# A change to a kernel

A Trainium2 kernel in raw Bass. Each change is traced through the code before it is run; then its result is given, and at the end why.

## The inputs

From the reference program:

~~~python
D_MODEL = 1024
BATCH = 1
SEQ = 256
DEPTH = 1
GRID_W = 64
CTX_LEN = 256
N_MIXERS = 2
N_HEADS = 16
HEAD_DIM = D_MODEL // N_HEADS
NA_MAX_ROWS = 8
NA_COLS = 16
POOL_SIZES = (2, 4, 8, 16)
N_POOL_GROUPS = len(POOL_SIZES)
POOL_GROUP_DIM = D_MODEL // N_POOL_GROUPS
N_EXPERTS = 32
TOP_K = 4
D_EXPERT = D_MODEL
SWIGLU_LIMIT = 7.0
SWIGLU_ALPHA = 1.702
RMS_EPS = 1e-6
N_ATTN_LAYERS = (DEPTH + N_MIXERS - 1) // N_MIXERS
N_POOL_LAYERS = DEPTH // N_MIXERS
kernel_name = 'hybrid_natten_pool_moe_dit'
_drawn_inputs = setup_inputs
def setup_inputs(seed: int = 0) -> dict:
    key = jax.random.key(seed)
    ks = jax.random.split(key, 20)
    f32 = jnp.float32
    D = D_MODEL
    nrm = lambda k, shape, s: jax.random.normal(k, shape, f32) * s
    return {
        'x': nrm(ks[0], (BATCH, SEQ, D), 1.0),
        'c': nrm(ks[1], (BATCH, D), 1.0),
        'ctx': nrm(ks[2], (BATCH, CTX_LEN, D), 1.0),
        'c_ctx': nrm(ks[3], (D,), 1.0),
        'ada_w': nrm(ks[4], (DEPTH, D, 6 * D), 0.5 * D ** -0.5),
        'ada_b': nrm(ks[5], (DEPTH, 6 * D), 0.02),
        'norm_g': 1.0 + nrm(ks[6], (DEPTH, 4, D), 0.05),
        'na_w_qkv': nrm(ks[7], (N_ATTN_LAYERS, D, 3 * D), D ** -0.5),
        'na_w_o': nrm(ks[8], (N_ATTN_LAYERS, D, D), D ** -0.5),
        'na_rpb': nrm(ks[9], (N_ATTN_LAYERS, N_HEADS, 2 * NA_MAX_ROWS - 1, 2 * NA_COLS - 1), 0.1),
        'pool_w': nrm(ks[10], (N_POOL_LAYERS, N_POOL_GROUPS, POOL_GROUP_DIM, POOL_GROUP_DIM), POOL_GROUP_DIM ** -0.5),
        'pool_b': nrm(ks[11], (N_POOL_LAYERS, N_POOL_GROUPS, POOL_GROUP_DIM), 0.02),
        'pool_scale': 1.0 + nrm(ks[12], (N_POOL_LAYERS, D), 0.1),
        'moe_w_router': nrm(ks[13], (DEPTH, D, N_EXPERTS), D ** -0.5),
        'moe_b_router': nrm(ks[14], (DEPTH, N_EXPERTS), 0.01),
        'moe_w_up': nrm(ks[15], (DEPTH, N_EXPERTS, D, 2 * D_EXPERT), D ** -0.5),
        'moe_b_up': nrm(ks[16], (DEPTH, N_EXPERTS, 2 * D_EXPERT), 0.02),
        'moe_w_down': nrm(ks[17], (DEPTH, N_EXPERTS, D_EXPERT, D), D_EXPERT ** -0.5),
        'moe_b_down': nrm(ks[18], (DEPTH, N_EXPERTS, D), 0.02),
    }
def setup_inputs(seed=0):
    import zlib
    import numpy as np
    out = dict(_drawn_inputs(seed))
    spreads = {}
    factors = {'na_rpb': 4.332, 'moe_b_up': 8.0, 'moe_b_down': 8.0, 'moe_b_router': 2.778}
    for name, (base, spread) in spreads.items():
        noise = np.random.default_rng([zlib.crc32(name.encode()), seed]).standard_normal(out[name].shape)
        drawn = base * np.exp(spread * noise) if base else spread * noise
        out[name] = __import__('jax').numpy.asarray(drawn.astype(out[name].dtype))
    for name, factor in factors.items():
        out[name] = (out[name] * factor).astype(out[name].dtype)
    return out
~~~

## The kernel

This version passes the check below. Parts that the changes do not touch are left out, as marked.

~~~python
from contextlib import ExitStack
import concourse.bass as bass
import numpy as np
from concourse import mybir
from concourse.alu_op_type import AluOpType as ALU
F32 = mybir.dt.float32
F32R = mybir.dt.float32r
BF16 = mybir.dt.bfloat16
I32 = mybir.dt.int32
ACT = mybir.ActivationFunctionType
AX = mybir.AxisListType
P = 128
D = 1024
TOK = 256
CTX = 256
KC = D // P
# ... lines 17 to 19 left out
E, TOPK = 32, 4
SLOTS = 64
TWICE = (6, 14, 22)
HALVES = (2, 4, 9, 11, 17, 19, 26, 28)
HALF_SLOTS = SLOTS // 2
SMALL_SHARE = TOK * TOPK * len(HALVES) // (E - 2)
MAX_EXTRA = SMALL_SHARE // (HALF_SLOTS + 1) + (TOK * TOPK - SMALL_SHARE) // (SLOTS + 1) + 1
# ... lines 27 to 35 left out
HALF = 512
RING = 12
ADA0, KK, VV, ADA1, WO = 0, 12, 16, 20, 28
EXP = ADA1 + 4
# ... lines 40 to 51 left out
def build(nc, x, c, ctx_in, c_ctx, ada_w, ada_b, norm_g, w_qkv, w_o, rpb, w_router, b_router,
          w_up, b_up, w_down, b_down, out):
    with ExitStack() as st:
# ... lines 55 to 59 left out
        def sem(name):
            return st.enter_context(nc.semaphore(name))
        pair = [st.enter_context(nc.psum_tensor(f"pair{i}", [P, 2, HALF], F32)) for i in range(4)]
        bank = [pair[i // 2][:, i % 2, :] for i in range(8)]
# ... lines 64 to 66 left out
        tokens = sb("tokens", [P, 4, D])
        extra = sb("extra", [P, 3 * D])
# ... lines 69 to 81 left out
        h2 = q_mem[:, :].rearrange("p (t d) -> p t d", t=2)
        v_round = also("v_round", [P, 4 * D])
        v_mem = sb("v_mem", [P, 4 * D])
# ... lines 85 to 102 left out
        late_high = also("late_high", [P, 4 * D])
        late = sb("late", [P, 4 * D])
        for i in range(4):
            mod_high.append(also("mod_high", [P, D]) if i == 3 else late_high[:, D * i:D * i + D])
            mod.append(sb("mod", [P, D]) if i == 3 else late[:, D * i:D * i + D])
        gate1, shift2, scale2, gate2 = mod
        h_high = [m.rearrange("p (k t) -> p k t", k=2) for m in (mod_high[0], mod_high[1], mod_high[2], mod_high[3][:, :])]
        probs = [extra[:, 512 * i:512 * i + 512] for i in range(4)]
        mod_rows = [extra[:, 2048 + HALF * g:2048 + HALF * g + HALF] for g in range(2)]
        gain_high = late_high[:, 3 * D:4 * D]
        adab = sb("adab", [P, 2, HALF])
# ... lines 114 to 121 left out
        small = pT_mem[:, 0:12 * E].rearrange("p (i e) -> p i e", e=E)
        pick = pT_mem[:, 384:512].rearrange("p (t s) -> p t s", t=2)
# ... lines 124 to 127 left out
        ones = sb("ones", [P, P])
        before = sb("before", [P, P])
        pmod = sb("pmod", [P, 1])
        slot_no = sb("slot_no", [P, 2, SLOTS])
# ... lines 132 to 143 left out
        rstd = sb("rstd", [P, 8, 2])
# ... lines 145 to 150 left out
        xe = hT_mem[:, 0:HALF]
# ... lines 152 to 155 left out
        rank_e, gate_e2 = small[:, 6:8, :], small[:, 4:6, :]
# ... lines 157 to 165 left out
        bsel = tables[0:3 * E, 640:640 + SLOTS // 2].bitcast(BF16)
        gate_slot = sb("gate_slot", [P, 1])
        zeros = sb("zeros", [1, P + HALF], BF16)
# ... lines 169 to 179 left out
        ring_free = sem("ring_free")
# ... lines 181 to 198 left out
        ssq_ready, ms_ready, rstd_ready = sem("ssq_ready"), sem("ms_ready"), sem("rstd_ready")
        mod_ready, tr_done, tr_act = sem("mod_ready"), sem("tr_done"), sem("tr_act")
        proj_done, proj_act, proj_dve = sem("proj_done"), sem("proj_act"), sem("proj_dve")
        bias_ready, bias_used = sem("bias_ready"), sem("bias_used")
        s_done, max_ready, exp_ready = sem("s_done"), sem("max_ready"), sem("exp_ready")
        sum_inv, prob_ready, pT_done, pT_ready = sem("sum_inv"), sem("prob_ready"), sem("pT_done"), sem("pT_ready")
        o_done, o_ready = sem("o_done"), sem("o_ready")
        wo_done, x1_ready, h2_ready = sem("wo_done"), sem("x1_ready"), sem("h2_ready")
        in_rows, colsT_done, wr_ready, logit0_done, logit0_ready = sem("in_rows"), sem("colsT_done"), sem("wr_ready"), sem("logit0_done"), sem("logit0_ready")
        x1T_done, x1T_ready, logit_done = sem("x1T_done"), sem("x1T_ready"), sem("logit_done")
# ... lines 209 to 214 stand in the diff
        owner_ready, rT_done, rT_ready, tables_done = sem("owner_ready"), sem("rT_done"), sem("rT_ready"), sem("tables_done")
        tables_ready, rank_ready, bsel_ready, bup_split = sem("tables_ready"), sem("rank_ready"), sem("bsel_ready"), sem("bup_split")
        xe_ready, xeT_done = sem("xe_ready"), sem("xeT_done")
        pick_ready, comb_ready = sem("pick_ready"), sem("comb_ready")
        gather_done, xT_ready, combT_done, combT_ready = sem("gather_done"), sem("xT_ready"), sem("combT_done"), sem("combT_ready")
        glu_done, glu_ready, lin_ready = sem("glu_done"), sem("glu_ready"), sem("lin_ready")
        sig_ready, pre_ready, act_ready = sem("sig_ready"), sem("pre_ready"), sem("act_ready")
        aT_low, aT_high, aT_dve, aT_act = sem("aT_low"), sem("aT_high"), sem("aT_dve"), sem("aT_act")
        y_ready, y_split, slot_gates = sem("y_ready"), sem("y_split"), sem("slot_gates")
        lin_done, y_done = sem("lin_done"), sem("y_done")
# ... lines 225 to 234 left out
        def tiles(b):
            rows = HALF_SLOTS if isinstance(b, int) and b < FIXED and PLACE_OF[b] in HALVES else SLOTS
            return P // rows, rows, D * rows // P
        def place_in_ring(q):
            return q - (q > OUTSIDE)
        def outside_columns(k, n):
            if k < 2:
                return hT_mem[:, 2048 + D * k + HALF * n:2048 + D * k + HALF * n + HALF]
            if k == 2:
                return bdown_mem[:, HALF * n:HALF * n + HALF]
            return hT_mem[:, HALF:2 * HALF] if n == 0 else v_mem[:, 3072:3584]
# ... lines 246 to 267 left out
        def step_columns(s):
            return slot_of(step_chunk(s)), slice(D * (s % 2), D * (s % 2) + D)
# ... lines 270 to 279 left out
        def two_rows(b):
            return by_row(q_mem[:, HALF * b:HALF * b + HALF])
# ... lines 282 to 287 left out
        def wpair(n, i):
            return ring[:, slot_of(n + i // 2), D * (i % 2):D * (i % 2) + D]
        def load_bias(eng, h):
            s = h % BIAS_SLOTS
            for half in range(2):
                first = (h * RPB_ROWS + 5 - half) * RPB_COLS + 15 - (GRID_W - 1)
                src = bass.AP(rpb.tensor, first, [[1, GRID_W], [RPB_COLS, BIAS_ROWS], [1, GRID_W]])
                dst = bias[64 * half:64 * half + 64, s, :]
# ... lines 296 to 308 left out
        def _(sp):
# ... lines 310 to 313 left out
            def source(n):
                if n in QQ:
                    return qkv_2k[QQ.index(n), :, :, 0:D]
                if n < VV:
                    return qkv_2k[n - KK, :, :, D:2 * D]
                if n < ADA1:
                    half, k4 = (n - VV) // 2, (n - VV) % 2
                    return qkv_4k[k4, :, :, 2 * D + HALF * half:2 * D + HALF * half + HALF]
# ... lines 322 to 326 left out
            def load_modulation(x, i):
                n = ADA0_CHUNKS[x][i]
                rows = ada_w[0].rearrange("(i k p) n -> i p k n", p=P, k=4)[i]
                for kind in range(2):
                    c0 = D * kind + TOK * x
                    sp.dma_start(wpair(n, kind).rearrange("p (k c) -> p k c", k=4), rows[:, :, c0:c0 + TOK]).then_inc(slot_in[n % RING], 16)
            def load(n):
# ... lines 334 to 336 left out
                elif n >= RING:
                    sp.wait_ge(ring_free, n - RING + 1)
# ... lines 339 to 364 left out
            def load_expert(e, p, chunks=range(PER)):
                for j in chunks:
                    q = PER * p + j
                    sp.wait_ge(ring_free, EXP + q - BUFS + (0 if q <= OUTSIDE + BUFS else 1))
                    sp.wait_ge(expert_in[j], 16 * p - (16 if j == OUTSIDE else 0))
                    load_chunk(e, j, p)
            def spread(g):
                sp.wait_ge(mod_rows_ready, g + 1)
                for j in range(4):
                    row = mod[2 * g + j // 2][:, HALF * (j % 2):HALF * (j % 2) + HALF]
# ... lines 375 to 380 left out
            def load_outside(pieces):
                rows = down_4k[0, 1].rearrange("p (k n) -> p k n", k=4)
                for k in pieces:
                    for n in range(1 if k < 3 else 2):
                        c = slice(HALF * n, HALF * n + HALF) if k == 3 else slice(0, D)
                        home = (hT_mem[:, 2048 + D * k:2048 + D * k + D] if k < 2 else bdown_mem if k == 2
# ... lines 387 to 410 left out
            load_chunk(0, 4, 0)
            for g in range(2):
                sp.wait_ge(in_mod[g], 256)
            sp.wait_ge(in_rows, 64)
            load_outside((2,))
            sp.wait_ge(bup_split, 1)
            sp.wait_ge(expert_in[0], 16)
            load_chunk(SECOND, 0, 1)
            for j in range(1, 3):
                sp.wait_ge(ring_free, ADA1 + 2 * j)
                sp.wait_ge(expert_in[j], 16)
# ... lines 422 to 428 stand in the diff
            sp.wait_ge(tables_ready, 1)
            for p in range(2, FIXED_PLACES):
                b = PLACE_OF.index(p)
                load_expert(sp.value_load(whose_i[0:1, b:b + 1], min_val=0, max_val=E - 1), p)
                if p == 2:
                    sp.wait_ge(outside_in, 5 * 16)
                    sp.wait_ge(ring_free, EXP + PER)
                    sp.dma_start(bdown, b_down[0]).then_inc(in_bdown, 16)
            last_block = number_of_blocks(sp)
            with sp.Fori(FIXED, last_block) as b:
                e = sp.value_load(whose_i[0:1, bass.ds(b, 1)], min_val=0, max_val=E - 1)
                for j in range(PER - 1):
                    sp.wait_ge(ring_free, b * PER + (EXP + PER * (FIXED_PLACES - FIXED - 1) + j + 1))
# ... lines 442 to 444 left out
                    for half, landed in enumerate((expert_in[j], last_up_in)):
                        n = slice(2 * D * half, 2 * D * half + 2 * D)
                        rows = up_2k[bass.ds(e, 1), j].rearrange("a p n -> (a p) n")
                        sp.dma_start(expert_chunk(FIXED_PLACES, j)[:, n], rows[:, n]).then_inc(landed, 16)
                sp.wait_ge(ring_free, b * PER + (EXP + PER * (FIXED_PLACES - FIXED - 1) + PER))
                for half, landed in enumerate((expert_in[PER - 1], last_in)):
                    n = slice(2 * D * half, 2 * D * half + 2 * D)
                    rows = down_4k[bass.ds(e, 1), 1].rearrange("a p n -> (a p) n")
                    sp.dma_start(expert_chunk(FIXED_PLACES, PER - 1)[:, n], rows[:, n]).then_inc(landed, 16)
            for t in range(2):
                for i in range(2):
                    h = slice(HALF * i, HALF * i + HALF)
# ... lines 457 to 460 left out
        def _(pool):
            g = nc.gpsimd
            n = 0
            g.memset(ones[:, :], 1.0).then_inc(pool_step, 1)
# ... lines 465 to 467 left out
            g.iota(slot_no[:, :, :], [[0, 2], [1, SLOTS]], base=1, channel_multiplier=0,
# ... lines 469 to 480 left out
            g.affine_select(out=before[:, :], in_=ones[:, :], compare_op=ALU.is_gt, fill=0.0, base=0,
                            pattern=[[1, P]], channel_multiplier=-1).then_inc(consts, 1)
            def powers(k, cols):
                pool.wait_ge(ms_ready, k + 1)
                g.tensor_tensor(rstd[:, k, 0:cols], ms[:, k, 0:cols], neghalf[:, 0:1].to_broadcast([P, cols]),
                                ALU.pow).then_inc(rstd_ready, 1)
            pool.wait_ge(adab_zero, 1)
            b0 = ada_b[0][0:2 * D].rearrange("(s x j n) -> s j x n", s=2, x=4, j=2)
# ... lines 489 to 494 left out
            pool.wait_ge(rstd_ready, 1)
# ... lines 496 to 503 left out
            g.tensor_scalar(qcol[:, :], qcol[:, :], -float(WIN // 2), 0.0, ALU.add, ALU.max).then_inc(pool_step, 1)
            pool.wait_ge(pool_step, 6)
            g.tensor_scalar(qcol[:, :], qcol[:, :], float(GRID_W - WIN), 0.0, ALU.min, ALU.add).then_inc(pool_step, 1)
# ... lines 507 to 512 left out
            g.tensor_tensor(wmask[:, :], wtmp[:, 0, :], wtmp[:, 1, :], ALU.add).then_inc(pool_step, 1)
# ... lines 514 to 522 left out
            for g_, j, i in ((0, 0, 1), (0, 1, 1), (1, 0, 2), (1, 1, 2), (1, 2, 3), (1, 3, 3)):
                h = slice(HALF * (j % 2), HALF * (j % 2) + HALF)
                pool.dma_start(gain_rows[32 * j:32 * j + 32, g_, :],
                               norm_g[0][i:i + 1, h].to_broadcast([32, HALF])).then_inc(in_gain, 16)
            def mask_bias(h):
# ... lines 528 to 530 left out
                g.tensor_tensor(rows8, rows8, wmask[:, :].unsqueeze(1).to_broadcast([P, BIAS_ROWS, GRID_W]),
                                ALU.add).then_inc(bias_ready, 1)
# ... lines 533 to 546 left out
        def _(sc):
# ... lines 548 to 552 left out
            def squares(t):
                s.activation(kT_mem[:, D * t:D * t + D], tokens[:, t, :], ACT.Square,
                             accum_out=ssq[:, t:t + 1]).then_inc(ssq_ready, 1)
# ... lines 556 to 580 left out
            s.activation(v_mem[:, :], ones[:, 0:1].to_broadcast([P, 4 * D]), ACT.Copy, scale=0.0).then_inc(v_zero, 1)
            sc.wait_ge(v_zero, 1)
            sc.dma_start(v_mem[0:1, :], ada_b[0][2 * D:6 * D].rearrange("(a n) -> a n", a=1)).then_inc(in_adab_rest, 16)
# ... lines 584 to 603 left out
            def take_projections(first):
                for i in range(first, first + (8 if first < 16 else 4), 2):
# ... lines 606 to 608 left out
                    else:
                        h = slice(HALF * ((i - 16) // 4), HALF * ((i - 16) // 4) + HALF)
# ... lines 611 to 643 left out
            def take_exp_gate(t):
                sc.wait_ge(exp_gate_in, t + 1)
                s.activation(small[:, 8 + t, :], small[:, t, :], ACT.Exp, bias=nmax[:, 0, t:t + 1]).then_inc(exp_gate, 1)
            def take_x1T(t, half):
                i = 2 * t + half
                sc.wait_ge(x1T_done, i + 1)
                s.activation(x1T[:, 4 * half:4 * half + 4, P * t:P * t + P], bank[i][:, :].rearrange("p (k t) -> p k t", k=4),
                             ACT.Copy).then_inc(x1T_ready, 1)
# ... lines 652 to 656 left out
            for t in range(2):
                if t == 1:
                    sc.wait_ge(ssq_ready, 7)
                for i in range(2):
                    if (t, i) != (1, 1):
                        sc.wait_ge(wo_done, 2 * t + i + 1)
                    else:
                        sc.wait_ge(ring_free, EXP)
                    s.activation(junk[:, HALF * i:HALF * i + HALF], bank[4 + 2 * t + i][:, :], ACT.Square,
                                 accum_out=ssq2[:, t, i:i + 1]).then_inc(ssq_ready, 1)
                if t == 1:
# ... lines 668 to 678 stand in the diff
            def take_xe(b):
                sc.wait_ge(gather_done, b + 1)
                s.activation(xe, bank[3][:, :], ACT.Copy).then_inc(xe_ready, 1)
            def take_xT(b):
                sc.wait_ge(xeT_done, b + 1)
                s.activation(xT, bank[3][:, :].rearrange("p (j s) -> p j s", j=4), ACT.Copy).then_inc(xT_ready, 1)
            take_xe(0)
            sc.wait_ge(gT_done, 1)
            s.activation(gT, bank[7][0:E, 0:TOK], ACT.Copy).then_inc(gT_ready, 1)
            take_xT(0)
# ... lines 689 to 717 left out
            for t in range(2):
# ... lines 719 to 722 left out
                sc.wait_ge(ssq_ready, 10 + t)
                s.activation(junk, carried_rows if t == 0 else acc[:, t, :], ACT.Square,
                             accum_out=ssq4[:, t:t + 1]).then_inc(ssq_ready, 1)
        @block.vector
        def _(ve):
            d = nc.vector
            steps = [0]
            def step(ins):
                ins.then_inc(dve_step, 1)
                steps[0] += 1
                ve.wait_ge(dve_step, steps[0])
# ... lines 734 to 741 left out
            def make_turns():
# ... lines 743 to 747 left out
                while b <= FIXED:
# ... lines 749 to 752 left out
                    else:
                        while end <= FIXED and turns[PLACE_OF[end]] - end == turns[PLACE_OF[b]] - b:
                            end += 1
                        d.tensor_scalar(turn[:, b:end], block_no[:, b:end], float(turns[PLACE_OF[b]] - b), None, ALU.add)
                    b = end
                d.tensor_scalar(number[:, :], pmod[0:E, :], 1.0, None, ALU.add)
                d.tensor_scalar(last_one[:, :], pmod[0:E, :], float(SECOND), None, ALU.is_equal)
                step(d.tensor_scalar(middle[:, :], pmod[0:E, :], float(SECOND), None, ALU.is_lt))
                for p in TWICE:
                    b = PLACE_OF.index(p) + 1
                    d.memset(turn_rank[:, b:b + 1], -float(SLOTS))
                step(d.scalar_tensor_tensor(middle[:, :], pmod[0:E, :], 0.0, middle[:, :], ALU.is_gt, ALU.mult))
            make_turns()
            def mean_squares(k, src, cols):
                d.tensor_scalar(ms[:, k, 0:cols], src, 1.0 / D, EPS, ALU.mult, ALU.add).then_inc(ms_ready, 1)
            def begin_norm(part):
                ve.wait_ge(ssq_ready, 2 * part + 2)
                mean_squares(part, ssq[:, 2 * part:2 * part + 2], 2)
            def norm_tokens(part):
                ve.wait_ge(rstd_ready, part + 1)
                for t in range(2 * part, 2 * part + 2):
                    d.tensor_scalar(tokens[:, t, :], tokens[:, t, :], rstd[:, part, t % 2:t % 2 + 1], None,
                                    ALU.mult).then_inc(mod_ready, 1)
            def sum_rows(i):
# ... lines 777 to 780 left out
                if k == 0:
                    ve.wait_ge(in_adab_rest, 16)
                    at = 0 if n == ADA1 else 2 * D
                    so_far = v_mem[:, at:at + 2 * D]
# ... lines 785 to 787 left out
                d.scalar_tensor_tensor(wchunk(n), wchunk(n), condT[:, k, 0:1], so_far, ALU.mult, ALU.add).then_inc(sums_done, 1)
            def add_rows(x_):
                n = slice(P * x_, P * x_ + P)
                ve.wait_ge(ring_free, ADA0_FREED[x_])
                ve.wait_ge(in_adab, 64)
                d.tensor_tensor(adab[:, 0, n], bank[x_ % 2][:, n], adab[:, 0, n], ALU.add).then_inc(rows_ready, 1)
            def take_columns(x_):
                n = slice(P * x_, P * x_ + P)
# ... lines 796 to 800 left out
                for part in range(2):
                    d.scalar_tensor_tensor(scol[:, x_, :, part], cols[:, 2:4, part], 1.0, gains, ALU.add, ALU.mult).then_inc(cols_ready, 1)
                    d.tensor_copy(hcol[:, x_, :, part], cols[:, 0:2, part]).then_inc(cols_ready, 1)
                ve.wait_ge(cols_ready, 4 * x_ + 4)
            def modulate_even(part, chunks):
                for k in chunks:
                    h = hT[:, k, TOK * part:TOK * part + TOK]
                    d.tensor_scalar(h, h, scol[:, ada_row(k), ada_group(k), part:part + 1],
                                    hcol[:, ada_row(k), ada_group(k), part:part + 1], ALU.mult, ALU.add).then_inc(mod_dve, 1)
# ... lines 810 to 835 left out
            def take_projections(first):
                for i in range(first + 1, first + (8 if first < 16 else 4), 2):
# ... lines 838 to 840 left out
                    else:
                        h = slice(HALF * ((i - 16) // 4), HALF * ((i - 16) // 4) + HALF)
# ... lines 843 to 896 left out
            def make_mod_rows(g):
# ... lines 898 to 903 left out
                else:
                    ins = d.scalar_tensor_tensor(mod_rows[1], bank[7][:, :], one_more[:, 0:1], gain_rows[:, 1, :],
                                                 ALU.add, ALU.mult)
                ins.then_inc(mod_rows_ready, 1)
            def scores(m):
# ... lines 909 to 913 left out
                d.tensor_tensor(sl, sl, bias[:, b0:b0 + 2, 2 * GRID_W * (1 - t):2 * GRID_W * (1 - t) + 256], ALU.add).then_inc(bias_used, 1)
# ... lines 915 to 946 left out
            def scale_router():
# ... lines 948 to 952 left out
                d.tensor_scalar(ident4, slot_no[:, 0, 0:E], pmod[:, 0:1], 1.0, ALU.subtract, ALU.is_equal)
                d.tensor_reduce(wr_sum, wr_shift.rearrange("p k e -> p e k"), AX.X, ALU.add).then_inc(wr_ready, 1)
# ... lines 955 to 960 left out
            d.tensor_copy(bup_parts[2 * E:3 * E, :], bup).then_inc(bup_split, 1)
            scale_router()
            logit, top, rest, gate_e, mask = (small[:, 2 * i:2 * i + 2, :] for i in (0, 1, 3, 4, 5))
            def choose(t):
                ve.wait_ge(logit_done, t + 1)
                ve.wait_ge(logit0_ready, 1)
                step(d.scalar_tensor_tensor(logit[:, t, :], bank[5 + 2 * t][:, 0:E], rstd[:, 3 + 2 * t, 0:1], logit0,
                                            ALU.mult, ALU.add))
                step(d.max(top[:, t, 0:8], logit[:, t, :]))
                d.tensor_scalar(nmax[:, 0, t:t + 1], top[:, t, 0:1], -1.0, None, ALU.mult).then_inc(exp_gate_in, 1)
# ... lines 971 to 984 stand in the diff
                if t == 1:
                    ve.wait_ge(logit0_done, 1)
                    d.tensor_tensor(logit0, bank[3][:, 0:E], br[:, :], ALU.add).then_inc(logit0_ready, 1)
                ve.wait_ge(rstd_ready, 3 + 2 * t)
                d.scalar_tensor_tensor(x1[:, t, :], tmp[:, t, :], rstd[:, 2 + 2 * t, 0:1], x1[:, t, :],
                                       ALU.mult, ALU.add).then_inc(x1_ready, 1)
                if t == 1:
                    choose(0)
                ve.wait_ge(x1_ready, t + 1)
# ... lines 994 to 1007 stand in the diff
                ins.then_inc(pick_ready, 1)
            def make_comb(ranks, gates, b):
                for t in range(2):
                    ins = d.tensor_scalar(comb[:, t, :, :], slot_no[:, :, :], ranks[:, t, bass.ds(b, 1)],
                                          gates[:, t, bass.ds(b, 1)], ALU.is_equal, ALU.mult)
# ... lines 1013 to 1019 stand in the diff
                step(d.tensor_tensor(gate_e[:, t, :], gate_e[:, t, :], mask[:, t, :], ALU.mult))
                step(d.tensor_reduce(top[:, t, 10:11], gate_e[:, t, :], AX.X, ALU.add))
                step(d.reciprocal(top[:, t, 11:12], top[:, t, 10:11]))
                d.tensor_scalar(gate_e2[:, t, :], gate_e[:, t, :], top[:, t, 11:12], None, ALU.mult).then_inc(gates_ready, 1)
            ve.wait_ge(gates_ready, 2)
            ve.wait_ge(counts_done, 1)
            step(d.tensor_copy(count, bank[6][0:E, 0:1]))
            d.tensor_scalar(small_one, count, float(HALF_SLOTS), middle[:, 0:1], ALU.is_le, ALU.mult).then_inc(heavy_ready, 1)
            d.tensor_scalar(heavy, count, float(SLOTS), middle[:, 0:1], ALU.is_gt, ALU.mult).then_inc(heavy_ready, 1)
            make_comb(rank_e, gate_e2, 0)
            for i in range(3):
                ins = d.tensor_scalar(owner3[E * i:E * i + E, 0:1], pmod[E * i:E * i + E, 0:1], 0.0, None, ALU.is_equal)
# ... lines 1032 to 1035 left out
            step(d.tensor_scalar(middle_turn, heavies, number[:, 0:1], None, ALU.add))
# ... lines 1037 to 1040 left out
            d.scalar_tensor_tensor(small_lead, small_lead, float(E), middle_turn, ALU.add, ALU.subtract)
            step(d.scalar_tensor_tensor(heavy_lead, heavies_before, 2.0, middle_turn, ALU.add, ALU.subtract))
            step(d.scalar_tensor_tensor(chosen_turn, heavy_lead, heavy, middle_turn, ALU.mult, ALU.add))
            step(d.scalar_tensor_tensor(chosen_turn, small_lead, small_one, chosen_turn, ALU.mult, ALU.add))
            step(d.tensor_scalar(my_turn, chosen_turn, middle[:, 0:1], last_one[:, 0:1], ALU.mult, ALU.add))
# ... lines 1046 to 1048 left out
            step(d.scalar_tensor_tensor(done, twice, 1.0, at_half, ALU.add, ALU.add))
            step(d.scalar_tensor_tensor(left, done, -float(SLOTS), count, ALU.mult, ALU.add))
            step(d.tensor_scalar(more[:, 0:1], left, 0.0, None, ALU.is_gt))
            step(d.scalar_tensor_tensor(more[:, 1:2], left, float(SLOTS), more[:, 0:1], ALU.is_gt, ALU.add))
            step(d.scalar_tensor_tensor(more[:, 2:3], left, float(2 * SLOTS), more[:, 1:2], ALU.is_gt, ALU.add))
            d.scalar_tensor_tensor(over, left, float(3 * SLOTS), more[:, 2:3], ALU.is_gt, ALU.add).then_inc(over_ready, 1)
            step(d.tensor_scalar(owner_fixed, turn[:, :], my_turn, None, ALU.is_equal))
# ... lines 1056 to 1059 left out
            step(d.tensor_scalar(place, block_no[:, :], -float(FIXED + 1), first, ALU.add, ALU.subtract))
            step(d.tensor_scalar(inside, place, over, None, ALU.is_lt))
            step(d.scalar_tensor_tensor(owner_over, place, 0.0, inside, ALU.is_ge, ALU.mult))
            step(d.scalar_tensor_tensor(base_over, place, done, owner_over, ALU.add, ALU.mult))
            d.tensor_tensor(owner, owner_fixed, owner_over, ALU.add)
            step(d.scalar_tensor_tensor(base, base_over, -float(SLOTS), base_fixed, ALU.mult, ALU.add))
# ... lines 1066 to 1071 left out
            d.tensor_scalar(total_i[:, :], bank[6][0:1, 128:129], float(FIXED + 1), None, ALU.add)
# ... lines 1073 to 1076 left out
            def add_part(t, b, is_first=False, banks=(6, 7)):
                ve.wait_ge(part_done, b * 4 + (2 * t + 2))
                for n in range(2):
                    dst = acc[:, t, HALF * n:HALF * n + HALF]
                    if is_first:
                        d.tensor_copy(dst, bank[banks[n]][:, :]).then_inc(acc_done, 1 + (4 if (t, n) == (0, 0) else 0))
                    else:
                        d.tensor_tensor(dst, dst, bank[banks[n]][:, :], ALU.add).then_inc(acc_done, 1)
            def block_step(b, is_first=False, is_second=False):
                ve.wait_ge(gather_done, b + 1)
                make_pick(rank_col, b + 1)
# ... lines 1088 to 1103 left out
                d.scalar_tensor_tensor(act, lin, 1.0, glu, ALU.add, ALU.mult).then_inc(act_ready, 1)
# ... lines 1105 to 1123 left out
            def last_mean(t):
                ve.wait_ge(ssq_ready, 11 + t)
                mean_squares(6 + t, ssq4[:, t:t + 1], 1)
            def finish(t):
                ve.wait_ge(gated, t + 1)
                ve.wait_ge(rstd_ready, 7 + t)
                for i in range(2):
                    h = slice(HALF * i, HALF * i + HALF)
                    d.scalar_tensor_tensor(tmp[:, t, h], tmp[:, t, h], rstd[:, 6 + t, 0:1], x1[:, t, h],
                                           ALU.mult, ALU.add).then_inc(fin_ready, 1)
# ... lines 1134 to 1141 left out
        def _(pe):
            mm, tr = nc.tensor.matmul, nc.tensor.transpose
            def idle_products(dst, count):
                for _ in range(count):
                    mm(dst[:, 0:P], ident[:, :], ident[:, :], start=True, stop=True)
            pe.wait_ge(consts, 9)
            idle_products(bank[3], 10)
# ... lines 1149 to 1161 left out
            def ada_block(x_, halves=range(2)):
                for i in halves:
                    n = ADA0_CHUNKS[x_][i]
                    chunk_here(pe, n)
                    for k in range(4 * i, 4 * i + 4):
                        for j in range(4):
                            c0 = D * (j // 2) + TOK * (k % 4) + P * (j % 2)
                            last = mm(bank[x_ % 2][32 * j:32 * j + 32, P * x_:P * x_ + P], condT[:, k, :],
                                      wchunk(n)[:, c0:c0 + P], start=k == 0, stop=k == KC - 1)
                    last.then_inc(ring_free, 1)
            def turn_columns(x_):
                pe.wait_ge(rows_ready, x_ + 1)
                n = slice(P * x_, P * x_ + P)
                tr(bank[2 + x_ % 2][:, n], adab[:, 0, n], ident[:, :]).then_inc(rowsT_done, 1)
            def sum_partitions(n):
                for j in range(4):
                    last = mm(bank[7][32 * j:32 * j + 32, :], ones[:, 0:32], wchunk(n)[:, HALF * j:HALF * j + HALF],
# ... lines 1179 to 1187 left out
            idle_products(bank[3], 10)
# ... lines 1189 to 1199 left out
            def query_step(k, tiles=range(KC)):
                parts = parts_of(k)
                if k == 0:
                    pe.wait_ge(tr_act, 4)
                    for b in range(KC // 2):
                        mm(q_bank(b), zeros[:, 0:P], zeros[:, P:P + HALF], start=True, stop=False)
                for i in tiles:
                    for part, (w, h) in parts:
                        last = mm(q_bank(i // 2)[:, TOK * (i % 2):TOK * (i % 2) + TOK], w[:, P * i:P * i + P], h[:, 0:TOK],
                                  start=False, stop=False)
                        if part == 0 and i == KC - 1 and k % 2 == 1:
                            last.then_inc(ring_free, 1)
                    if i == KC - 1:
                        last.then_inc(split_used, 1)
                    if k == KC - 1 and i % 2 == 1:
                        mm(q_bank(i // 2), zeros[:, 0:P], zeros[:, P:P + HALF], start=False, stop=True).then_inc(proj_done, 1)
# ... lines 1216 to 1234 left out
            for s in range(KC, 2 * KC):
                k = s % KC
                parts = parts_of(s)
                for i in range(8):
# ... lines 1239 to 1241 left out
                    for part, (w, h) in parts:
                        last = mm(bank[i][:, :], w[:, P * i:P * i + P], h,
                                  start=k == 0 and part == 0, stop=k == KC - 1 and part == 2)
                        if part == 0 and i == 7 and k % 2 == 1:
                            last.then_inc(ring_free, 1)
# ... lines 1247 to 1250 left out
            def value_step(s):
                half, k2 = (s - 2 * KC) // 4, (s - 2 * KC) % 4
# ... lines 1253 to 1255 left out
                for k in (2 * k2, 2 * k2 + 1):
                    c = slice(HALF * (k % 2), HALF * (k % 2) + HALF)
                    for t in range(4):
                        i = 4 * half + t
                        if k == 0:
                            pe.wait_ge(proj_act if i % 2 == 0 else proj_dve, 2 + i // 2 + 1)
                        tok = slice(P * t, P * t + P)
                        h_up, h_low = h_high[k // 2][:, k % 2, tok], hT_low[:, k, tok]
                        for part, (w, h) in enumerate(((w_low, h_up), (w_up, h_up), (w_up, h_low))):
                            last = mm(bank[i][:, :], h, w[:, c], start=k == 0 and part == 0, stop=k == KC - 1 and part == 2)
                            if part == 0 and t == 3 and s % 2 == 1 and k % 2 == 1:
                                last.then_inc(ring_free, 1)
# ... lines 1268 to 1271 left out
            def score(m):
# ... lines 1273 to 1275 left out
                for j in range(2):
                    p0 = HD * j
                    last = mm(pair[m % 2][:, j, :], qT[p0:p0 + HD, p, P * t:P * t + P], kT[p0:p0 + HD, p, :],
# ... lines 1279 to 1288 left out
            def mix(m):
# ... lines 1290 to 1293 left out
                for kc in range(4):
                    for j in range(2):
                        h = 2 * p + j
                        last = mm(bank[6][HD * j:HD * j + HD, P * t:P * t + P], v[:, kc, HD * h:HD * h + HD],
# ... lines 1298 to 1329 left out
            for t in range(2):
                for i in range(2):
                    for k in range(KC):
                        if t == 0 and i == 0 and k % 2 == 0:
                            chunk_here(pe, WO + k // 2)
                        if t == 1 and i == 1 and k == 0:
                            pe.wait_ge(wr_ready, 1)
                        last = mm(bank[4 + 2 * t + i][:, :], oT[:, k, P * t:P * t + P],
                                  wpair(WO, k)[:, HALF * i:HALF * i + HALF], start=k == 0, stop=k == KC - 1)
                        if t == 1 and i == 1 and k % 2 == 1:
                            last.then_inc(ring_free, 1)
                    if (t, i) != (1, 1):
                        last.then_inc(wo_done, 1)
                    if (t, i) == (0, 1):
                        pe.wait_ge(in_rows, 64)
# ... lines 1345 to 1350 stand in the diff
                pe.wait_ge(x1_ready, t + 1)
                if t == 1:
                    pe.wait_ge(logit0_ready, 1)
                for i in range(2 * t, 2 * t + 2):
                    for j in range(4):
                        k = 4 * (i % 2) + j
# ... lines 1357 to 1362 stand in the diff
                    pe.wait_ge(x1T_ready, 2 * t + half + 1)
                    for j in range(4):
                        k = 4 * half + j
# ... lines 1366 to 1382 stand in the diff
                for t in range(2):
                    for n in range(parts):
                        last = mm(bank[3][rows * n:rows * n + rows, 0:cols], pick[:, t, 0:rows], h2[:, t, cols * n:cols * n + cols],
                                  start=t == 0, stop=t == 1)
                        if (t, n) == (0, 0) and frees:
                            last.then_inc(ring_free, 1)
                last.then_inc(gather_done, 1)
            def transpose_xe(b):
                pe.wait_ge(xe_ready, b + 1)
                for j in range(KC // tiles(b)[0]):
# ... lines 1393 to 1399 stand in the diff
            pe.wait_ge(gates_ready, 2)
            for t in range(2):
                last = tr(bank[7][0:E, P * t:P * t + P], gate_e2[:, t, :], ident[:, :])
            last.then_inc(gT_done, 1)
            transpose_xe(0)
            pe.wait_ge(rank_ready, 1)
            pe.wait_ge(gT_ready, 1)
            for t in range(2):
                last = tr(bank[7][0:E, P * t:P * t + P], rank_e[:, t, :], ident[:, :])
            last.then_inc(rT_done, 1)
            pe.wait_ge(heavy_ready, 2)
            mm(bank[6][0:E, 8:10], before[0:E, 0:E], classes, start=True, stop=True)
            mm(bank[6][0:E, 10:12], ones[0:E, 0:E], classes, start=True, stop=True).then_inc(heavy_counted, 1)
            def count_extra():
                pe.wait_ge(over_ready, 1)
                mm(bank[6][0:E, 12:13], before[0:E, 0:E], over, start=True, stop=True).then_inc(first_done, 1)
            def make_tables():
                pe.wait_ge(owner_ready, 1)
                pe.wait_ge(rT_ready, 1)
                mm(bank[6][0:1, 64:64 + NCOL], pmod[0:E, 0:1], owner, start=True, stop=True)
                mm(bank[6][0:1, 128:129], over, ones[0:E, 0:1], start=True, stop=True)
                for t in range(2):
                    mm(bank[5][:, NCOL * t:NCOL * t + NCOL], rT[:, P * t:P * t + P], owner, start=True, stop=False)
                    mm(bank[5][:, NCOL * t:NCOL * t + NCOL], ones[0:E, :], base, start=False, stop=True)
                for t in range(2):
                    last = mm(bank[5][:, NCOL * (2 + t):NCOL * (3 + t)], gT[:, P * t:P * t + P], owner, start=True, stop=True)
                last.then_inc(tables_done, 1)
            def carry(t, banks):
                for n in range(2):
                    mm(bank[banks[n]][:, :], ident[:, :], acc[:, t, HALF * n:HALF * n + HALF], start=True, stop=False)
            def combine(t, b, banks=(6, 7), carried=False):
# ... lines 1431 to 1436 left out
                if has_biases:
                    pe.wait_ge(in_bdown, 16)
                    for n in range(2):
                        mm(bank[banks[n]][:, :], gT[:, P * t:P * t + P], bdown[:, HALF * n:HALF * n + HALF],
                           start=True, stop=False)
                opened = has_biases or carried
                for part in (y_high, y_low):
                    for n in range(2):
                        last = mm(bank[banks[n]][:, :], combT[64 * n:64 * n + 64, t, :], part[64 * n:64 * n + 64, :],
# ... lines 1446 to 1448 left out
            def nothing(start):
                return mm(bank[2][:, :], zeros[:, 0:P], zeros[:, P:P + HALF], start=start, stop=not start)
            def block_step(b, p, is_first=False, is_again=False, is_last=True):
                parts, rows, cols = tiles(b)
                def up_out(half, n):
                    out_ = bank[half][rows * n:rows * n + rows, 0:cols]
                    return out_ if parts == 2 else out_.rearrange("p (c j) -> p c j", j=2)
                def up_columns(w, half, n):
                    c0 = D * half + HALF * (n if parts == 2 else n // 2)
                    if parts == 2:
                        return w[:, c0:c0 + HALF]
                    return w[:, c0:c0 + HALF].rearrange("p (c u j) -> p u c j", u=2, j=2)[:, n % 2, :, :]
                def up(half, k):
                    w = expert_chunk(p, k // 2)[:, 2 * D * (k % 2):2 * D * (k % 2) + 2 * D]
                    per = KC // parts
                    r0 = rows * (k // per)
                    for n in range(parts):
                        last = mm(up_out(half, n), xT[:, k % per, r0:r0 + rows], up_columns(w, half, n),
                                  start=is_first and k == 0, stop=k == KC - 1)
                    return last
                def add_bias(half):
                    for n in range(parts):
                        ins = mm(up_out(half, n), bsel[:, 0:rows], up_columns(bup_parts, half, n),
                                 start=not is_first, stop=False)
                        if (half, n) == (0, 0) and not (is_first or is_again):
                            ins.then_inc(ring_free, 1)
# ... lines 1475 to 1479 left out
                def up_chunk(j):
# ... lines 1481 to 1484 left out
                    if is_last:
                        last.then_inc(ring_free, 1)
# ... lines 1487 to 1510 left out
                for t in range(2):
# ... lines 1512 to 1514 left out
                    for n in range(parts):
                        last = mm(bank[4][rows * n:rows * n + rows, P * t:P * t + P], comb[:, t, 0, 0:rows], ident[:, :],
# ... lines 1517 to 1527 left out
                gather(b + 1, frees=is_last)
                pe.wait_ge(act_ready, b + 1)
                for j in range(2):
                    last = tr(bank[5][:, P * j:P * j + P], act[:, j:HALF:4] if parts == 2 else act[:, j:2 * P:2], ident[:, :])
# ... lines 1532 to 1534 left out
                if parts == 2:
                    pe.wait_ge(slot_gates, b + 1)
                    for j in range(2):
                        last = tr(bank[4][:, P * j:P * j + P], act[:, 2 + j:HALF:4], ident[:, :])
# ... lines 1539 to 1545 left out
                for k in range(KC):
                    half, j = k // 4, k % 4
                    if j == 0:
                        chunk_arrived(UPS + half)
                    if k == KC - 2 and not is_fixed(b):
                        pe.wait_ge(last_in, b * 16 + 16 * (1 - FIXED))
                    outside = is_first and UPS + half == OUTSIDE
                    w = None if outside else expert_chunk(p, UPS + half)[:, D * j:D * j + D]
                    per = KC // parts
                    r0 = rows * (k // per)
                    for n in range(parts):
                        c0 = cols * n % HALF
                        last = mm(bank[2][rows * n:rows * n + rows, c0:c0 + cols], aT[:, k % per, r0:r0 + rows],
                                  outside_columns(j, n) if outside else w[:, cols * n:cols * n + cols],
                                  start=k == 0 and parts == 2, stop=k == KC - 1 and parts == 2)
                    if k == 3 and is_last:
                        last.then_inc(ring_free, 1)
# ... lines 1563 to 1584 left out
def kernel(**inputs):
# ... lines 1586 to 1593 left out
    args.append(nc.dram_tensor("out_x", (1, TOK, D), F32, kind="ExternalOutput").ap())
# ... lines 1595 to 1597 left out
~~~

## The check

Each version is built for the chip and then run in the instruction-level simulator with its race detector on. The run must end, and the outputs must be finite and agree with the reference within bounds. A version can fail by a data race, a semaphore race, a deadlock, NaN or inf, wrong values, a read of memory that it has not written, or a refusal by the build. The simulator fills memory that was never written with NaN and refuses most reads of bytes that still belong to an earlier tile. The race detector takes semaphore waits and drains, with what follows from them, as order. Queue order serves between TensorE's matmuls and transposes, except in the row-tile case below; on another engine it does not order a compute instruction's write after an earlier compute instruction's read, whatever the distance. It also counts as data races, when nothing orders them, two engines on one PSUM bank and 32-partition quadrant, reads included; two matmuls from different row tiles of one tiling mode into one bank and quadrant; and two Pool instructions in which different Q7 cores both read or both write the same 16 partitions, the cores being counted from each operand's start partition. A wait on an engine's compute instruction covers its earlier compute instructions. Most reads of SBUF or PSUM bytes last written under another tensor's name are refused, padding included.

## Change 1, to the kernel above

~~~diff
--- before.py
+++ after.py
@@ -209,6 +209,7 @@
         part_logit_done, part_logit_ready = sem("part_logit_done"), sem("part_logit_ready")
         mx_used = sem("mx_used")
         exp_gate_in, exp_gate = sem("exp_gate_in"), sem("exp_gate")
+        rank0_done, pick0_ready = sem("rank0_done"), sem("pick0_ready")
         mask_ready, gates_ready, rank_done = sem("mask_ready"), sem("gates_ready"), sem("rank_done")
         gT_done, gT_ready = sem("gT_done"), sem("gT_ready")
         counts_done, blocks_ready, first_done = sem("counts_done"), sem("blocks_ready"), sem("first_done")
@@ -422,7 +423,7 @@
                 load_chunk(SECOND, j, 1)
             sp.wait_ge(part_logit_done, 2)
             load_outside((0, 1, 3))
-            sp.wait_ge(h2_ready, 2)
+            sp.wait_ge(h2_ready, 3)
             sp.wait_ge(expert_in[3], 16)
             load_chunk(SECOND, 3, 1)
             load_expert(SECOND, 1, range(4, PER))
@@ -668,11 +669,11 @@
                     for half in range(2):
                         take_x1T(0, half)
                     take_part_logit(0)
+                    for half in range(2):
+                        take_x1T(1, half)
                 sc.wait_ge(x1_ready, t + 1)
                 sc.wait_ge(ssq_ready, 6 + 3 * t)
                 s.activation(junk, x1[:, t, :], ACT.Square, accum_out=ssq3[:, t:t + 1]).then_inc(ssq_ready, 1)
-            for half in range(2):
-                take_x1T(1, half)
             take_part_logit(1)
             take_exp_gate(0)
             take_exp_gate(1)
@@ -971,14 +972,21 @@
                 step(d.memset(top[:, t, TOPK:8], NOT_A_LOGIT))
                 step(d.match_replace(rest[:, t, :], top[:, t, 0:8], logit[:, t, :], NOT_A_LOGIT))
                 d.tensor_tensor(mask[:, t, :], rest[:, t, :], logit[:, t, :], ALU.not_equal).then_inc(mask_ready, 1)
+            def finish_rows(t, h):
+                d.scalar_tensor_tensor(h2[:, t, h], h2[:, t, h], rstd[:, 3 + 2 * t, 0:1], shift2[:, h],
+                                       ALU.mult, ALU.add).then_inc(h2_ready, 1)
             ve.wait_ge(in_res, 16)
             ve.wait_ge(in_mod[0], 256)
             ve.wait_ge(in_mod[1], 256)
             for t in range(2):
                 for i in range(2):
-                    ve.wait_ge(ssq_ready, 5 + 3 * t + i)
+                    if (t, i) != (1, 1):
+                        ve.wait_ge(wo_done, 2 * t + i + 1)
+                    else:
+                        ve.wait_ge(ring_free, EXP)
                     h = slice(HALF * i, HALF * i + HALF)
                     d.tensor_tensor(tmp[:, t, h], bank[4 + 2 * t + i][:, :], gate1[:, h], ALU.mult).then_inc(mx_used, 1)
+                ve.wait_ge(ssq_ready, 6 + 3 * t)
                 step(d.tensor_tensor(ssq2[:, t, 0:1], ssq2[:, t, 0:1], ssq2[:, t, 1:2], ALU.add))
                 mean_squares(2 + 2 * t, ssq2[:, t, 0:1], 1)
                 ve.wait_ge(mx_used, 2 * t + 2)
@@ -994,14 +1002,24 @@
                 step(d.tensor_tensor(h2[:, t, :], x1[:, t, :], scale2[:, :], ALU.mult))
                 ve.wait_ge(ssq_ready, 7 + 3 * t)
                 mean_squares(3 + 2 * t, ssq3[:, t:t + 1], 1)
-                ve.wait_ge(rstd_ready, 4 + 2 * t)
-                d.scalar_tensor_tensor(h2[:, t, :], h2[:, t, :], rstd[:, 3 + 2 * t, 0:1], shift2[:, :],
-                                       ALU.mult, ALU.add).then_inc(h2_ready, 1)
+                if t == 0:
+                    ve.wait_ge(rstd_ready, 4)
+                    finish_rows(0, slice(0, D))
+            def rank_tokens(t):
+                return d.scalar_tensor_tensor(rank_e[:, t, :], bank[0][:, E * t:E * t + E], 1.0, mask[:, t, :], ALU.add, ALU.mult)
+            def pick_first(t):
+                return d.tensor_scalar(pick[:, t, :], slot_no[:, 0, :], rank_e[:, t, 0:1], None, ALU.is_equal)
+            ve.wait_ge(rank0_done, 1)
+            step(rank_tokens(0))
+            pick_first(0).then_inc(pick0_ready, 1)
+            ve.wait_ge(rstd_ready, 6)
             choose(1)
+            finish_rows(1, slice(0, HALF))
             ve.wait_ge(rank_done, 1)
-            d.scalar_tensor_tensor(rank_e, bank[0][:, 0:2 * E].rearrange("p (t e) -> p t e", t=2), 1.0, mask, ALU.add,
-                                   ALU.mult).then_inc(rank_ready, 1)
+            rank_tokens(1).then_inc(rank_ready, 1)
             ve.wait_ge(rank_ready, 1)
+            pick_first(1).then_inc(pick_ready, 1)
+            finish_rows(1, slice(HALF, D))
             def make_pick(ranks, b):
                 for t in range(2):
                     ins = d.tensor_scalar(pick[:, t, :], slot_no[:, 0, :], ranks[:, t, bass.ds(b, 1)], None, ALU.is_equal)
@@ -1013,7 +1031,6 @@
                 ins.then_inc(comb_ready, 1)
             def make_bsel(b):
                 d.tensor_copy(bsel, owner3[:, bass.ds(b, 1)].to_broadcast([3 * E, SLOTS])).then_inc(bsel_ready, 1)
-            make_pick(rank_e, 0)
             for t in range(2):
                 ve.wait_ge(mask_ready, t + 1)
                 ve.wait_ge(exp_gate, t + 1)
@@ -1345,6 +1362,7 @@
                         tr(bank[7][:, 0:2 * KC], ada_rows[:, :], ident[0:2 * KC, 0:2 * KC]).then_inc(colsT_done, 1)
             pe.wait_ge(wr_ready, 2)
             mm(bank[3][:, 0:E], ones[:, :], wr_sum, start=True, stop=True).then_inc(logit0_done, 1)
+            mask = small[:, 10:12, :]
             for t in range(2):
                 if t == 1:
                     idle_products(bank[4], 2)
@@ -1357,6 +1375,7 @@
                         last = tr(bank[i][:, P * j:P * j + P], x1[:, t, P * k:P * k + P], ident[:, :])
                     last.then_inc(x1T_done, 1)
                 pe.wait_ge(mx_used, 2 * t + 2)
+                pe.wait_ge(ssq_ready, 6 + 3 * t)
                 if t == 1:
                     idle_products(bank[4], 2)
                 for half in range(2):
@@ -1366,17 +1385,26 @@
                         last = mm(bank[4 + 2 * t][32 * j:32 * j + 32, 0:P], wr2[:, k, :], x1T[:, k, P * t:P * t + P],
                                   start=half == 0, stop=half == 1)
                 last.then_inc(part_logit_done, 1)
+                if t == 1:
+                    pe.wait_ge(mask_ready, 1)
+                    mm(bank[0][:, 0:E], before[:, :], mask[:, 0, :], start=True, stop=True).then_inc(rank0_done, 1)
+                    mm(bank[0][:, E:2 * E], ones[:, :], mask[:, 0, :], start=True, stop=False)
                 pe.wait_ge(part_logit_ready, t + 1)
                 mm(bank[5 + 2 * t][:, 0:E], part_logit[:, t, :], ident4, start=True, stop=True).then_inc(logit_done, 1)
-            mask = small[:, 10:12, :]
-            pe.wait_ge(mask_ready, 1)
-            mm(bank[0][:, 0:E], before[:, :], mask[:, 0, :], start=True, stop=True)
-            mm(bank[0][:, E:2 * E], ones[:, :], mask[:, 0, :], start=True, stop=False)
-            idle_products(bank[4], 6)
+            def gather_first(t):
+                for n in range(2):
+                    pe.wait_ge(h2_ready, 1 if t == 0 else 2 + n)
+                    last = mm(bank[3][SLOTS * n:SLOTS * n + SLOTS, :], pick[:, t, :], h2[:, t, HALF * n:HALF * n + HALF],
+                              start=t == 0, stop=t == 1)
+                if t == 1:
+                    last.then_inc(gather_done, 1)
+            pe.wait_ge(pick0_ready, 1)
+            gather_first(0)
             pe.wait_ge(mask_ready, 2)
             mm(bank[0][:, E:2 * E], before[:, :], mask[:, 1, :], start=False, stop=True).then_inc(rank_done, 1)
             idle_products(bank[4], 3)
-            pe.wait_ge(h2_ready, 2)
+            pe.wait_ge(pick_ready, 1)
+            gather_first(1)
             def gather(b, frees=False):
                 parts, rows, cols = tiles(b)
                 pe.wait_ge(pick_ready, b + 1)
@@ -1393,7 +1421,6 @@
                     c0 = 2 * P * (j // 2) + j % 2
                     last = tr(bank[3][:, P * j:P * j + P], xe[:, c0:c0 + 2 * P - 1:2], ident[:, :])
                 last.then_inc(xeT_done, 1)
-            gather(0)
             for t in range(2):
                 last = mm(bank[6][0:E, 0:1], mask[:, t, :], ones[:, 0:1], start=t == 0, stop=t == 1)
             last.then_inc(counts_done, 1)
~~~

### Trace

1. The hunks in order.
- New semaphores `rank0_done`, `pick0_ready`.
- Sync: wait on `h2_ready` goes from 2 to 3.
- ScalarE: `take_x1T(1, half)` moves inside the `t == 1` branch, ahead of the Square of `x1[:, 1, :]`. Touches banks 2 and 3, `x1T_done`, `x1T_ready`.
- VectorE: new `finish_rows`. The wait before the `tmp` multiply changes from `ssq_ready` to `wo_done` / `ring_free`. A wait on `ssq_ready >= 6 + 3t` is added after the two multiplies. Touches banks 4 to 7.
- VectorE: `h2` tile 1 is finished in two halves. Ranks and picks are made per tile from bank 0.
- VectorE: `make_pick(rank_e, 0)` removed.
- TensorE: `mask` defined earlier.
- TensorE: wait on `ssq_ready >= 6 + 3t` added after `mx_used`.
- TensorE: the rank matmuls of tile 0 move into the `t == 1` trip. `gather_first` writes bank 3. Six idle products are removed.
- TensorE: `gather(0)` removed.

2. Values of `ssq_ready`. `begin_norm` waits for 2 and 4, so four token Squares come first. In the ScalarE loop, t=0 gives 5 (bank 4), 6 (bank 5) and 7 (Square of x1 tile 0). t=1 gives 8 (bank 6), 9 (bank 7) and 10. The old VectorE wait `5 + 3 * t + i` gives 5, 6, 8, 9, exactly the ScalarE read of the bank VectorE was about to read. The new `6 + 3 * t` gives 6 and 9, which cover both `ssq2[:, t, :]` columns before the add, so that sum stays ordered.

3. Are the two readers of banks 4 to 7 still kept apart? ScalarE:
`sc.wait_ge(wo_done, 2 * t + i + 1)`, then `s.activation(junk[...], bank[4 + 2 * t + i][:, :], ACT.Square, accum_out=...)`.
VectorE, new:
`ve.wait_ge(wo_done, 2 * t + i + 1)`, then `d.tensor_tensor(tmp[:, t, h], bank[4 + 2 * t + i][:, :], gate1[:, h], ALU.mult)`.
- (0,0): both wait `wo_done >= 1` and read bank 4, partitions 0 to 127.
- (0,1): both wait 2 and read bank 5.
- (1,0): both wait 3 and read bank 6.
- (1,1): both wait `ring_free >= EXP`, with EXP = 24, and read bank 7.

4. Does another wait order the (0,0) pair? VectorE's printed waits before the loop are `in_res`, `in_mod[0]` and `in_mod[1]`, which are DMA semaphores. Its `ssq_ready >= 6` wait comes after both multiplies. ScalarE has no wait on `mx_used` before its Square. A chain ordering one read after the other would need an increment made by that read or issued after it. ScalarE's read increments only `ssq_ready` to 5, which VectorE no longer waits for beforehand. VectorE's read increments only `mx_used`, which ScalarE's loop does not consult at t=0. For (1,0), ScalarE's `ssq_ready >= 7` follows x1 tile 0 and so covers VectorE's t=0 reads only. The Trainium skill, "PSUM — Partial Sum Buffer", states that a ScalarE read and a VectorE read of one bank and quadrant collide, with wrong data for the readers. The check counts this as a data race, reads included. The pair on bank 4 is unordered on every schedule.

5. The added TensorE wait `ssq_ready >= 6 + 3t` protects the logit matmuls into bank 4+2t and 5+2t from ScalarE's reads. It orders TensorE after ScalarE and does nothing for VectorE against ScalarE.

6. Does the moved `take_x1T(1, ·)` deadlock? It waits `x1T_done` 3 and 4. TensorE gives these after `x1_ready >= 2` and `logit0_ready >= 1`. VectorE reaches `x1_ready` 2 after `ssq_ready >= 9` and `rstd_ready >= 5`. ScalarE passes 9 before this point. TensorE's t=0 trip needs `x1T_ready` 1 and 2 and `part_logit_ready` 1, which ScalarE issues just ahead of the moved lines. No cycle forms. Bank 3 is read at `logit0` before the transposes through `logit0_ready`.

7. Bank 0, tile 0 ranks. TensorE issues `mm(bank[0][:, 0:E], ...).then_inc(rank0_done, 1)` and straight after it `mm(bank[0][:, E:2 * E], ones, mask[:, 0, :], start=True, stop=False)`. VectorE waits `rank0_done >= 1` and reads `bank[0][:, 0:32]` on all partitions. The second matmul comes after the increment, so the wait does not cover it. VectorE's waits between `rank0_done` and `rank_tokens(0)` are none. A TensorE write and a VectorE read share bank 0 in all four quadrants at disjoint columns, which the same skill page says still collides. This is a second unordered pair, later in the program than step 4.

8. The third rank matmul, at `mask_ready >= 2`, follows `pick0_ready >= 1`, which follows the stepped `rank_tokens(0)`. That one is ordered. Its `start=False` adds onto columns 32 to 63, whose bits the second matmul set. No `start=True` matmul into bank 0 lies between them in the printed lines.

9. Bank 3, `gather_first(0)`. The last reader is ScalarE's `take_x1T(1, 1)`, which TensorE passes at `x1T_ready >= 4` inside the t=1 trip. n=0 writes partitions 0 to 63 and n=1 writes 64 to 127, each opened with `start=True` in its own quadrants, so neither clears the other's bits. Idle products in between go to bank 4. The output is 64 partitions by 512 fp32 columns, one bank. `take_xe(0)` waits `gather_done >= 1`, given by the last matmul of t=1.

10. Counts of `h2_ready`: 1 for tile 0, 2 for tile 1 low half, 3 for the high half. `gather_first` waits 1, then 2 and 3, matching the columns read. Sync's wait of 3 equals the old meaning of 2. `finish_rows(1, ·)` follows `rstd_ready >= 6` and the stepped write of `h2[:, 1, :]`. All increments come from VectorE in order.

11. `pick_ready` still reaches 1 once for block 0, from `pick_first(1)`, after `rank_ready >= 1`. `rank_ready` from `rank_tokens(1)` covers `rank_tokens(0)` on the same engine, so TensorE's transposes of `rank_e` are ordered. `rank_tokens(0)` reads `mask[:, 0, :]` after `rank0_done`, which follows `mask_ready >= 1`. `rank_tokens(1)` has the same chain through `rank_done`. `choose(1)` reads `rstd[:, 5, 0:1]` behind the added `rstd_ready >= 6`. `pick` and `rank_e` lie in `pT_mem` at columns 384 to 511 and 192 to 255, written under that name before each read.

12. Deadlock around `rank0_done`: it needs `mask_ready` 1 from `choose(0)`, issued right after `x1_ready` 2, and `x1T_ready` 4. VectorE first waits `ssq_ready >= 10`, which ScalarE gives after the moved copies without needing VectorE again. The chain completes.

13. Weighing. No printed line gives the build a reason to refuse, and no cycle of waits was found. Two PSUM bank conflicts stand. The first met is ScalarE's Square against VectorE's multiply on bank 4, both released by `wo_done >= 1` with no order between them, and repeated on banks 5, 6 and 7. The second is the matmul into `bank[0][:, E:2 * E]` against `rank_tokens(0)`. The forecast is a data race, reported first on bank 4.

Verdict before the run: it fails with a data race (chance of passing: 3 in 100).

### Result

The version failed with a data race.

~~~text
PsumBankConflict: PSUM bank conflict (core 0): DVE READ(pair2) and the earlier Activation READ(pair2) both use PSUM bank 4, partitions 0-31, and nothing orders them: the earlier instruction is Activation instruction #103 and engine DVE is only synchronized with Activation instructions through #101.
Prior Instruction I-2214 : ACT Activation wait:S[wo_done]>=1 out=[dt.float32@v_mem_set+2048:[[4096, 128], [1, 512]], dt.float32@ssq2_set:[[4, 128], [1, 1]]] in=[dt.float32@pair2_set:[[1024, 128], [1, 512]], 0, 1, 0] func=ActivationFunctionType.Square  update:S[ssq_ready]++1
Current Instruction I-2820 : DVE TensorTensor wait:S[wo_done]>=1 out=[dt.float32@v_mem_set:[[4096, 128], [1, 512]]] in=[dt.float32@pair2_set:[[1024, 128], [1, 512]], dt.float32@late_set:[[4096, 128], [1, 512]]] op=AluOpType.mult  update:S[mx_used]++1
~~~

## Trying a fix

Step 4 found it: I-2214, ACT's Square, and I-2820, DVE's multiply, read bank 4, both released by `wo_done` at 1. DVE needs ACT #103 but knows only #101. Restoring `ssq_ready` at 5, 6, 8, 9 supplies it; step 7's bank 0 matmul must follow `pick0_ready`.

~~~diff
--- before.py
+++ after.py
@@ -981,8 +981,5 @@
             for t in range(2):
                 for i in range(2):
-                    if (t, i) != (1, 1):
-                        ve.wait_ge(wo_done, 2 * t + i + 1)
-                    else:
-                        ve.wait_ge(ring_free, EXP)
+                    ve.wait_ge(ssq_ready, 5 + 3 * t + i)
                     h = slice(HALF * i, HALF * i + HALF)
                     d.tensor_tensor(tmp[:, t, h], bank[4 + 2 * t + i][:, :], gate1[:, h], ALU.mult).then_inc(mx_used, 1)
@@ -1389,5 +1386,4 @@
                     pe.wait_ge(mask_ready, 1)
                     mm(bank[0][:, 0:E], before[:, :], mask[:, 0, :], start=True, stop=True).then_inc(rank0_done, 1)
-                    mm(bank[0][:, E:2 * E], ones[:, :], mask[:, 0, :], start=True, stop=False)
                 pe.wait_ge(part_logit_ready, t + 1)
                 mm(bank[5 + 2 * t][:, 0:E], part_logit[:, t, :], ident4, start=True, stop=True).then_inc(logit_done, 1)
@@ -1401,4 +1397,5 @@
             pe.wait_ge(pick0_ready, 1)
             gather_first(0)
+            mm(bank[0][:, E:2 * E], ones[:, :], mask[:, 0, :], start=True, stop=False)
             pe.wait_ge(mask_ready, 2)
             mm(bank[0][:, E:2 * E], before[:, :], mask[:, 1, :], start=False, stop=True).then_inc(rank_done, 1)
~~~

Each multiply on banks 4 to 7 now follows the Square of the same bank. The moved matmul follows `pick0_ready`, hence the stepped read of bank 0, and still opens columns 32 to 63 before the accumulating matmul. ScalarE reaches counts 5, 6, 8 and 9 without waiting for those multiplies, so no cycle appears. The remaining risk is a fault in left-out lines around the reordered ScalarE copies; a pass is likely. Chance of passing: 85 in 100.

The patched version passed the check.

The pass confirms both edits together; neither was run alone, and the patched version was not run on a chip. The patch cures both bank conflicts but gives up starting VectorE's multiplies as soon as `wo_done` or `ring_free` allows. The `ssq_ready >= 6 + 3 * t` waits on VectorE and TensorE are now redundant. The forecast's "without waiting for those multiplies" is false for 8 and 9: `x1_ready` puts them after tile 0's multiplies. The forecast's "must follow `pick0_ready`" is stricter than the rule: putting the `rank0_done` increment on the second matmul would also order that matmul against VectorE's read.

## Why change 1 failed

The check counts two engines on one PSUM bank and quadrant as a race unless something orders them, reads included. The Trainium skill, "PSUM — Partial Sum Buffer", agrees: it reports a collision error and mostly wrong data for overlapping readers, so on the chip the run can end in error with wrong values. Before the change, VectorE's wait on ScalarE's Square of the same bank kept the two reads apart.

The trace in hindsight. Steps 3 and 4 decided it, naming the very pair in the message.

Step 2 inferred four token Squares from the waits in `begin_norm`, the calls being left out; the pass with the restored waits fits it. Step 4 listed only the waits just ahead of the loop, not earlier ones such as the printed `ssq_ready` wait of `begin_norm` or any in left-out lines; the message settles that none of them covers the Square of bank 4. Step 7's second fault was never reported by a run, as the failing run stopped at bank 4. In the patched version its matmul follows `pick0_ready`. Steps 6 and 12 leaned on the left-out body of `take_part_logit` and the left-out calls of `powers`; the pass shows no deadlock there.

To carry over. When a wait ahead of a PSUM access is removed or replaced, list every other engine that touches that bank and quadrant, readers included, and find the wait that orders each pair. Check likewise for a matmul into the same bank and quadrant issued after the increment that releases a reader.
